# A change to a kernel

A Trainium2 kernel in Tile. Each change is traced through the code before it is run; then its result is given, and at the end why.

## The inputs

From the reference program:

~~~python
D_MODEL = 1024
BATCH = 1
SEQ = 512
DEPTH = 4
N_MIXERS = 3
EXPAND = 2
D_INNER = EXPAND * D_MODEL
POOL_WINDOWS = (2, 4, 8, 16)
N_POOL_GROUPS = len(POOL_WINDOWS)
POOL_GROUP = D_INNER // N_POOL_GROUPS
CONV_WIDTH = 3
N_HEADS = 16
QK_NOPE_DIM = 128
QK_ROPE_DIM = 64
V_HEAD_DIM = D_INNER // N_HEADS
Q_LORA_RANK = 384
KV_LORA_RANK = 256
MLA_IN_DIM = Q_LORA_RANK + KV_LORA_RANK + QK_ROPE_DIM + D_INNER
ATTN_SCALE = (QK_NOPE_DIM + QK_ROPE_DIM) ** -0.5
ROPE_BASE = 10000.0
Q_BLOCK = 128
NORM_EPS = 1e-6
MAX_POS_OFFSET = 1024
N_POOL = (DEPTH + 2) // 3
N_CONV = (DEPTH + 1) // 3
N_MLA = DEPTH // 3
kernel_name = "hybrid_pool_conv_mla_gated_trunk"
_drawn_inputs = setup_inputs
def setup_inputs(seed: int = 0) -> dict:
    key = jax.random.key(seed)
    ks = jax.random.split(key, 20)
    def normal(k, shape, scale):
        return jax.random.normal(k, shape, jnp.float32) * scale
    def gain(k, shape):
        return 1.0 + 0.02 * jax.random.normal(k, shape, jnp.float32)
    x = normal(ks[0], (BATCH, SEQ, D_MODEL), 1.0)
    offset = jax.random.randint(ks[1], (BATCH, 1), 0, MAX_POS_OFFSET, dtype=jnp.int32)
    positions = (offset + jnp.arange(SEQ, dtype=jnp.int32)[None, :]).astype(jnp.int32)
    return {
        "x": x,
        "positions": positions,
        "pool_norm": gain(ks[2], (N_POOL, D_MODEL)),
        "pool_w_in": normal(ks[3], (N_POOL, D_MODEL, 2 * D_INNER), D_MODEL ** -0.5),
        "pool_w_grp": normal(ks[4], (N_POOL, N_POOL_GROUPS, POOL_GROUP, POOL_GROUP), POOL_GROUP ** -0.5),
        "pool_scale": gain(ks[5], (N_POOL, D_INNER)),
        "pool_w_out": normal(ks[6], (N_POOL, D_INNER, D_MODEL), D_INNER ** -0.5),
        "conv_norm": gain(ks[7], (N_CONV, D_MODEL)),
        "conv_w_in": normal(ks[8], (N_CONV, D_MODEL, 4 * D_INNER), D_MODEL ** -0.5),
        "conv_w": normal(ks[9], (N_CONV, CONV_WIDTH, D_INNER), CONV_WIDTH ** -0.5),
        "conv_w_out": normal(ks[10], (N_CONV, D_INNER, D_MODEL), D_INNER ** -0.5),
        "mla_norm": gain(ks[11], (N_MLA, D_MODEL)),
        "mla_w_in": normal(ks[12], (N_MLA, D_MODEL, MLA_IN_DIM), D_MODEL ** -0.5),
        "mla_q_norm": gain(ks[13], (N_MLA, Q_LORA_RANK)),
        "mla_w_q_up": normal(ks[14], (N_MLA, Q_LORA_RANK, N_HEADS * (QK_NOPE_DIM + QK_ROPE_DIM)), Q_LORA_RANK ** -0.5),
        "mla_kv_norm": gain(ks[15], (N_MLA, KV_LORA_RANK)),
        "mla_w_kv_up": normal(ks[16], (N_MLA, KV_LORA_RANK, N_HEADS * (QK_NOPE_DIM + V_HEAD_DIM)), KV_LORA_RANK ** -0.5),
        "mla_w_out": normal(ks[17], (N_MLA, D_INNER, D_MODEL), D_INNER ** -0.5),
        "final_norm": gain(ks[18], (D_MODEL,)),
    }
def setup_inputs(seed=0):
    import zlib
    import numpy as np
    out = dict(_drawn_inputs(seed))
    spreads = {}
    factors = {'pool_scale': 3.72,
     'conv_norm': 2.807,
     'mla_norm': 8.0,
     'mla_q_norm': 8.0,
     'mla_kv_norm': 8.0,
     'final_norm': 2.901}
    for name, (base, spread) in spreads.items():
        noise = np.random.default_rng([zlib.crc32(name.encode()), seed]).standard_normal(out[name].shape)
        drawn = base * np.exp(spread * noise) if base else spread * noise
        out[name] = __import__('jax').numpy.asarray(drawn.astype(out[name].dtype))
    for name, factor in factors.items():
        out[name] = (out[name] * factor).astype(out[name].dtype)
    return out
~~~

## The kernel

This version passes the check below. Parts that the changes do not touch are left out, as marked.

~~~python
from contextlib import ExitStack
import numpy as np
import concourse.bass as bass
import concourse.tile as tile
from concourse import mybir
from concourse._compat import with_exitstack
F32 = mybir.dt.float32
F32R = mybir.dt.float32r
I32 = mybir.dt.int32
AF = mybir.ActivationFunctionType
ALU = mybir.AluOpType
PSUM = bass.MemoryType.PSUM
P = 128
S = 512
D = 1024
DI = 2048
KD = D // P
KI = DI // P
NT = S // P
H = 16
DN = 128
DR = 64
QL = 384
KVL = 256
EPS = 1e-6
SCALE = float((DN + DR) ** -0.5)
WINDOWS = (2, 4, 8, 16)
# ... lines 28 to 34 stand in the diff
PC = {}
_n = 0
for _name, _w in (
    ("pool_norm0", 8), ("pool_norm1", 8), ("conv_norm", 8), ("mla_norm", 8),
    ("q_norm", 3), ("kv_norm", 2), ("pool_scale0", 16), ("pool_scale1", 16),
    ("conv_w", 48),
):
    PC[_name] = (_n, _w)
    _n += _w
NPAR = _n
C_ID, C_MASK, C_INV, C_FREQ, C_SIGN, NCON = 0, 128, 640, 704, 705, 706
@with_exitstack
# ... lines 47 to 55 stand in the diff
    def nm(s):
        cnt[0] += 1
# ... lines 58 to 71 stand in the diff
    nc.scalar.activation(act0, act0, AF.Silu)
    ident = con[:, C_ID : C_ID + P]
    maskw = con[:, C_MASK : C_MASK + S]
    ones = cp.tile([P, P], F32R, name="ones")
# ... lines 76 to 101 stand in the diff
        nc.tensor.matmul(pwarm, dummy[:, :P], dummy, start=True, stop=True)
    def pcol(name, i):
        return par[:, PC[name][0] + i : PC[name][0] + i + 1]
    def split(src, s, eng="act", w=S):
        h, l = ut(s + "h", F32R, w), ut(s + "l", F32R, w)
        if eng == "act":
            nc.scalar.activation(h, src, AF.Copy)
        else:
# ... lines 110 to 121 stand in the diff
        else:
            nc.scalar.activation(h, raw, AF.Copy)
            nc.vector.tensor_tensor(out=l, in0=raw, in1=f(h), op=ALU.subtract)
        return h, l
    def mm3(out, ah, al, bh, bl, first, last):
        nc.tensor.matmul(out, ah, bh, start=first, stop=False)
        nc.tensor.matmul(out, ah, bl, start=False, stop=False)
        nc.tensor.matmul(out, al, bh, start=False, stop=last)
    def mtile(out, wh, wl, xs, k0=0, kn=KD, ktot=KD, stride=P, off=0):
        for k in range(kn):
            c = slice(k * stride + off, k * stride + off + P)
            mm3(out, wh[:, c], wl[:, c], *xs[k0 + k], first=(k0 + k == 0), last=(k0 + k == ktot - 1))
    class Stats:
        def __init__(self, dim, n):
            self.dim, self.n, self.i, self.sum = dim, n, 0, None
        def add(self, t):
            sq = ut("sq")
            nc.scalar.activation(sq, t, AF.Square)
            if self.sum is None:
                self.sum = sq
            else:
                eng = nc.vector if self.i == self.n - 1 else nc.gpsimd
                eng.tensor_tensor(out=self.sum, in0=self.sum, in1=sq, op=ALU.add)
            self.i += 1
            if self.i == self.n:
                self.parts = split(self.sum, "ss")
        def rows(self):
            st = ps("st")
            for t in self.parts:
                nc.tensor.matmul(st, ones, t, start=(t is self.parts[0]), stop=(t is self.parts[1]))
            v = sp.tile([P, NT], F32, tag="sv", name=nm("sv"))
            for i in range(NT):
                d = sp.tile([P, P], F32, tag="sd", name=nm("sd"))
                nc.vector.tensor_tensor_reduce(
                    out=d, in0=st[:, i * P : (i + 1) * P], in1=ident, scale=1.0 / self.dim, scalar=EPS,
                    op0=ALU.mult, op1=ALU.add, accum_out=v[:, i : i + 1],
                )
            r = sp.tile([P, NT], F32, tag="sr", name=nm("sr"))
            nc.gpsimd.tensor_tensor(out=r, in0=v, in1=mhalf, op=ALU.pow)
            return r
        def start(self):
            r = self.rows()
            rh = sp.tile([P, NT], F32R, tag="rh", name=nm("rh"))
            nc.vector.tensor_copy(rh, r)
            nc.vector.tensor_tensor(out=r, in0=r, in1=f(rh), op=ALU.subtract)
            self.dg = []
            for t in (f(rh), r):
                dg = ut("dg", F32R)
                for i in range(NT):
                    nc.vector.tensor_scalar_mul(dg[:, i * P : (i + 1) * P], ident, t[:, i : i + 1])
                self.dg.append(dg)
        def bcast(self):
            pr = ps("pr")
            nc.tensor.matmul(pr, ones, self.dg[0], start=True, stop=False)
            nc.tensor.matmul(pr, ones, self.dg[1], start=False, stop=True)
            R = ut("R")
            nc.scalar.activation(R, pr, AF.Copy)
# ... lines 179 to 242 stand in the diff
                    lo = 2 * d - 1
                    nc.gpsimd.tensor_tensor(out=nx[:, lo:], in0=cur[:, lo:], in1=cur[:, lo - d : S + PAD - d], op=ALU.add)
                    cur, d = nx, 2 * d
                pd = ut("pd")
                nc.vector.scalar_tensor_tensor(out=pd, in0=cur[:, PAD:], scalar=1.0 / w, in1=u[:, PAD:], op0=ALU.mult, op1=ALU.subtract)
                hd = sp.tile([P, PAD], F32, tag="hd", name=nm("hd"))
# ... lines 249 to 259 stand in the diff
                    for e in range(2):
# ... lines 261 to 318 stand in the diff
        ang, n0, nh, t = ut("ang"), ut("n0"), ut("nh"), ut("t")
        sin, cos = cp.tile([P, S], F32, name="sin"), cp.tile([P, S], F32, name="cos")
        ts = nc.vector.tensor_scalar
        nc.vector.tensor_copy(t, pi)
        ts(out=ang, in0=t, scalar1=con[:, C_FREQ : C_FREQ + 1], scalar2=None, op0=ALU.mult)
        mg = 1.5 * 2.0**23
        ts(out=n0, in0=ang, scalar1=float(1 / (2 * np.pi)), scalar2=mg, op0=ALU.mult, op1=ALU.add)
        ts(out=n0, in0=n0, scalar1=mg, scalar2=None, op0=ALU.subtract)
        mh = mg * 2048.0
        ts(out=nh, in0=n0, scalar1=mh, scalar2=None, op0=ALU.add)
        ts(out=nh, in0=nh, scalar1=mh, scalar2=None, op0=ALU.subtract)
        nc.vector.tensor_tensor(out=n0, in0=n0, in1=nh, op=ALU.subtract)
        c1 = 6.28125
        c2 = float(np.float32(round((2 * np.pi - c1) * 2.0**21) / 2.0**21))
        c3 = float(2 * np.pi - c1 - c2)
        r = ang
        for c in (c1, c2, c3):
            for n in (nh, n0):
                nc.vector.scalar_tensor_tensor(out=r, in0=n, scalar=-c, in1=r, op0=ALU.mult, op1=ALU.add)
        pi32 = float(np.nextafter(np.float32(np.pi), np.float32(0)))
        ts(out=r, in0=r, scalar1=pi32, scalar2=-pi32, op0=ALU.min, op1=ALU.max)
        nc.scalar.activation(sin, r, AF.Sin)
        hp = cp.tile([P, 1], F32, name="hp")
        nc.gpsimd.memset(hp, float(np.pi / 2))
        ts(out=t, in0=r, scalar1=-1.0, scalar2=None, op0=ALU.mult)
        nc.vector.tensor_tensor(out=t, in0=t, in1=r, op=ALU.max)
        nc.scalar.activation(cos, t, AF.Sin, scale=-1.0, bias=hp)
        return cos, sin
    def mla_layer(xn, cos, sin):
        win = a["mla_in"]
# ... lines 349 to 362 stand in the diff
            nc.vector.tensor_tensor(out=kr0, in0=kr0, in1=cos, op=ALU.mult)
# ... lines 364 to 374 stand in the diff
            for i, t in enumerate(tiles):
                n = ut("ln")
# ... lines 377 to 394 stand in the diff
        vs, qrs, qk, sm, tt = {}, {}, {}, {}, {}
        hold, last = {}, {}
        def values(g):
            wh, wl = wchunk(wv[g], pool=True)
            for tk in range(NT):
                pv = ps("pv")
                for k in range(2):
                    ts_ = slice(tk * P, (tk + 1) * P)
                    xh, xl = kvl[k]
                    c = slice(k * S, (k + 1) * S)
                    nc.tensor.matmul(pv, xh[:, ts_], wh[:, c], start=(k == 0), stop=False)
                    nc.tensor.matmul(pv, xh[:, ts_], wl[:, c], start=False, stop=False)
                    nc.tensor.matmul(pv, xl[:, ts_], wh[:, c], start=False, stop=(k == 1))
                vs[g, tk] = split(pv, "v")
        def qrope(g):
            wh, wl = wchunk(wq[8 + g], 768, pool=True)
            ab = []
            for e in range(2):
                pa = ps("pa")
                mtile(pa, wh, wl, ql, kn=3, ktot=3, stride=2 * P, off=e * P)
                t = ut("qr")
                nc.scalar.activation(t, pa, AF.Copy)
                ab.append(t)
            A, B = ab
            t1, t2 = ut("t1"), ut("t2")
            nc.vector.tensor_tensor(out=t1, in0=A, in1=cos, op=ALU.mult)
            nc.vector.tensor_tensor(out=t2, in0=B, in1=sin, op=ALU.mult)
            nc.vector.tensor_tensor(out=t1, in0=t1, in1=t2, op=ALU.subtract)
# ... lines 423 to 426 left out
            order = [parts[0], parts[2], parts[1], parts[3]]
            for hh in range(4):
                st = ut("qrs", F32R)
# ... lines 430 to 443 left out
        def scores(h):
# ... lines 445 to 449 left out
            for i in range(NT - 1, -1, -1):
# ... lines 451 to 458 left out
                pt = views[i]
# ... lines 460 to 470 left out
        def turn_p(h):
# ... lines 472 to 475 left out
            for j in range(NT):
                lo = j * P
                pj = ps("pj")
                for i in range(j, NT):
                    nc.tensor.transpose(pj[:, i * P : (i + 1) * P], pts[i][:, lo : lo + P], ident)
                th, tl = views[j]
                nc.scalar.activation(th, pj[:, lo:], AF.Copy)
                nc.vector.tensor_tensor(out=tl, in0=pj[:, lo:], in1=f(th), op=ALU.subtract)
                tt[h].append((th, tl))
        def mix(h):
            po = ps("po")
            dv = slice((h % 4) * P, (h % 4 + 1) * P)
            for j, (th, tl) in enumerate(tt.pop(h)):
                lo = j * P
                vh, vl = vs[h // 4, j]
                nc.tensor.matmul(po[:, lo:], vh[:, dv], th, start=(j == 0), stop=False)
                nc.tensor.matmul(po[:, lo:], vh[:, dv], tl, start=False, stop=False)
                nc.tensor.matmul(po[:, lo:], vl[:, dv], th, start=False, stop=(j == NT - 1))
            nc.vector.tensor_tensor(out=szs[h], in0=po, in1=szs[h], op=ALU.mult)
        ys = []
        def split_y(eng=nc.vector):
            h, l = ut("yh", F32R), ut("yl", F32R)
            t = szs[len(ys)]
            nc.scalar.activation(h, t, AF.Copy)
            eng.tensor_tensor(out=l, in0=t, in1=f(h), op=ALU.subtract)
            ys.append((h, l))
# ... lines 502 to 508 stand in the diff
                if g < 3:
                    if (e, pos) == VALUES_AT[g]:
                        values(g + 1)
                    if (e, pos) == ROTARY_AT[g]:
# ... lines 513 to 522 left out
            if h >= SPLIT_Y_FROM:
                for _ in range(2):
                    split_y(nc.gpsimd)
            if h + 1 == H:
                o0 = ps("o")
                out_half(a["mla_out"], ys, 0, 0, o0, pool=True)
            turn_p(h)
            extra(4)
        mix(H - 1)
        while len(ys) < H:
# ... lines 533 to 576 stand in the diff
    def turn(g):
        for c in range(2):
            pt = ps("xt")
            for q in range(4):
                nc.tensor.transpose(pt[:, q * P : (q + 1) * P], xt[4 * c + q][:, g * P : (g + 1) * P], ident)
# ... lines 582 to 592 stand in the diff
        nc.vector.tensor_tensor(out=t, in0=po, in1=t, op=ALU.add)
# ... lines 594 to 626 stand in the diff
        b = slice(i * P, (i + 1) * P)
# ... lines 628 to 638 stand in the diff
            nc.scalar.activation(fsq[:, c], t[:, c], AF.Square, accum_out=acc)
            nc.vector.scalar_tensor_tensor(out=v, in0=acc, scalar=1.0 / D, in1=v, op0=ALU.mult, op1=ALU.add)
        r = sp.tile([P, 1], F32, tag="fr", name=nm("fr"))
        nc.gpsimd.tensor_tensor(out=r, in0=v, in1=mhalf[:, 0:1], op=ALU.pow)
        for c in range(2):
            if c:
                nc.vector.tensor_tensor(out=t, in0=t, in1=gf[1], op=ALU.mult)
            o = ut("fo")
            if c:
                nc.scalar.activation(o, t, AF.Copy, scale=r)
            else:
                nc.vector.tensor_scalar_mul(o, xtok[i, c], r)
            (nc.scalar if c else nc.sync).dma_start(a["out"][i * P : (i + 1) * P, c * S : (c + 1) * S], o)
def _constants():
    con = np.zeros((P, NCON), np.float32)
    con[:, C_ID : C_ID + P] = np.eye(P, dtype=np.float32)
    q, k = np.arange(P)[:, None], np.arange(P)[None, :]
    con[:, C_MASK + S - P : C_MASK + S] = np.where(k <= q, 0.0, -1e30).astype(np.float32)
    t = np.arange(1, PAD + 1, dtype=np.float32)
    for g, w in enumerate(WINDOWS):
        con[:, C_INV + PAD * g : C_INV + PAD * (g + 1)] = np.float32(1.0) / np.minimum(t, np.float32(w))
    freq = (ROPE_BASE ** (-np.arange(0, DR, 2) / DR)).astype(np.float32)
    con[:, C_FREQ] = np.tile(freq, P // 32)
    con[:, C_SIGN] = np.tile(np.repeat(np.array([-1.0, 1.0], np.float32), 32), 2)
    return con
def _layout(i):
# ... lines 665 to 673 stand in the diff
        "xT": i["x"][0].T,
        "positions": i["positions"],
        "con": _constants(),
        "par": np.concatenate(
            [cols(i["pool_norm"][0]), cols(i["pool_norm"][1]), cols(i["conv_norm"][0]), cols(i["mla_norm"][0]),
# ... lines 679 to 696 stand in the diff
    out["q_up"] = np.concatenate([nope, rot], axis=0)
    kv = i["mla_w_kv_up"][0].reshape(2, P, H, 2, P)
    for n, e in (("k_up", 0), ("v_up", 1)):
        out[n] = kv[:, :, :, e].reshape(2, P, 4, S).transpose(2, 1, 0, 3).reshape(4, P, CH)
    return {k: np.ascontiguousarray(v) for k, v in out.items()}
# ... lines 702 to 708 stand in the diff
        for k, v in arrays.items()
    }
    aps["out"] = nc.dram_tensor("out", (S, D), F32, kind="ExternalOutput").ap()
    with tile.TileContext(nc, schedule_with_timeline_sim=True) as tc:
        trunk_kernel(tc, aps)
    r = _run(nc, [arrays], core_ids=[0])
    return np.asarray(r.results[0]["out"]).reshape(1, S, D)
~~~

## The check

Each version is built for the chip and then run in the instruction-level simulator with its race detector on. The run must end, and the outputs must be finite and agree with the reference within bounds. A version can fail by a data race, a semaphore race, a deadlock, NaN or inf, wrong values, a read of memory that it has not written, or a refusal by the build. The simulator fills memory that was never written with NaN and refuses most reads of bytes that still belong to an earlier tile. Tile gives a tile its slot at its first write; tiles of one tag take their slots in the order in which the code first writes them, while other ready work may be reordered; a deadlock over slots is found when the kernel is built.

## Change 1, to the kernel above

~~~diff
--- before.py
+++ after.py
@@ -28,7 +28,11 @@
 ROPE_BASE = 10000.0
 PAD = 16
 CH = 1024
+HS = S // 2
+KK = KD // 2
 WARM = 8
+NW = 12
+NU = 74
 VALUES_AT = ((0, 3), (2, 0), (2, 0))
 ROTARY_AT = ((2, 1), (1, 1), (1, 1))
 SPLIT_Y_FROM = 10
@@ -47,9 +51,8 @@
 def trunk_kernel(ctx: ExitStack, tc: tile.TileContext, a):
     nc = tc.nc
     cp = ctx.enter_context(tc.tile_pool(name="cp", bufs=1))
-    xp = ctx.enter_context(tc.tile_pool(name="xp", bufs=1))
-    wp = ctx.enter_context(tc.tile_pool(name="wp", bufs=3))
-    up = ctx.enter_context(tc.tile_pool(name="up", bufs=67))
+    wp = ctx.enter_context(tc.tile_pool(name="wp", bufs=NW))
+    up = ctx.enter_context(tc.tile_pool(name="up", bufs=NU))
     sp = ctx.enter_context(tc.tile_pool(name="sp", bufs=4))
     pp = ctx.enter_context(tc.tile_pool(name="pp", bufs=8, space=PSUM))
     cnt = [0]
@@ -58,14 +61,20 @@
         return f"{s}_{cnt[0]}"
     def ut(s, dt=F32, w=S):
         return up.tile([P, S + PAD], dt, tag="u", name=nm(s))[:, :w]
+    def wt(s, dt=F32, w=CH):
+        return wp.tile([P, CH], dt, tag="w", name=nm(s))[:, :w]
+    def halves(t):
+        return t.rearrange("p (a b) -> p a b", b=HS)
+    def twice(t):
+        return t.unsqueeze(1).to_broadcast([P, 2, HS])
     def ps(s):
         return pp.tile([P, S], F32, tag="ps", name=nm(s))
     def f(t):
         return t.bitcast(F32)
     con = cp.tile([P, NCON], F32, name="con")
     par = cp.tile([P, NPAR], F32, name="par")
-    xt = [xp.tile([P, S], F32, name=f"x{m}") for m in range(KD)]
-    dummy = cp.tile([P, S], F32R, name="dummy")
+    xt = [ut("x") for m in range(KD)]
+    dummy = ut("dummy", F32R)
     nc.vector.memset(f(dummy), 0.0)
     act0 = cp.tile([P, 1], F32, name="act0")
     nc.gpsimd.memset(act0, 0.0)
@@ -76,26 +85,22 @@
     nc.gpsimd.memset(f(ones), 1.0)
     mhalf = cp.tile([P, NT], F32, name="mhalf")
     nc.gpsimd.memset(mhalf, -0.5)
-    raw0 = {}
+    def load_pair(src):
+        r, r4, s13 = wt("wr"), ut("wq"), wt("s13")
+        nc.sync.dma_start(r, src[:, :CH])
+        nc.sync.dma_start(r4, src[:, CH + S :])
+        for q in range(2):
+            nc.sync.dma_start(s13[:, q * S : (q + 1) * S], src[:, CH : CH + S])
+        nc.gpsimd.dma_start(s13, src[:, :CH], accum_op=ALU.add)
+        return r, r4, s13
     def load_x(m):
         nc.sync.dma_start(xt[m], a["xT"][m * P : (m + 1) * P, :])
-    def load_w(m, hf):
-        raw0[m, hf] = ut("wr")
-        nc.sync.dma_start(raw0[m, hf], a["pool_in0"][m][:, hf * S : (hf + 1) * S])
     load_x(0)
     nc.sync.dma_start(par, a["par"])
-    load_w(0, 0)
-    load_w(1, 0)
-    for m in range(1, 4):
+    load_x(1)
+    loaded = [load_pair(a["pool_in0"][0])]
+    for m in range(2, KD):
         load_x(m)
-    load_w(0, 1)
-    load_w(1, 1)
-    for m in range(4, KD):
-        load_x(m)
-    raw2 = []
-    for m in (2, 3):
-        raw2.append(wp.tile([P, CH], F32, tag="wr", name=nm("wr")))
-        nc.sync.dma_start(raw2[-1], a["pool_in0"][m])
     nc.sync.dma_start(con, a["con"])
     pwarm = ps("warm")
     for i in range(WARM):
@@ -110,12 +115,10 @@
             nc.vector.tensor_copy(h, src)
         nc.vector.tensor_tensor(out=l, in0=src, in1=f(h), op=ALU.subtract)
         return h, l
-    def wchunk(src, width=CH, pool=False, raw=None):
-        if raw is None:
-            raw = wp.tile([P, CH], F32, tag="wr", name=nm("wr"))[:, :width]
-            nc.sync.dma_start(raw, src)
-        h = wp.tile([P, CH], F32R, tag="wh", name=nm("wh"))[:, :width]
-        l = wp.tile([P, CH], F32R, tag="wl", name=nm("wl"))[:, :width]
+    def wchunk(src, width=CH, pool=False):
+        raw = wt("wr", w=width)
+        nc.sync.dma_start(raw, src)
+        h, l = wt("wh", F32R, width), wt("wl", F32R, width)
         if pool:
             nc.gpsimd.tensor_scalar(out=h, in0=raw, scalar1=1.0, scalar2=1.0, op0=ALU.mult, op1=ALU.mult)
             nc.gpsimd.tensor_tensor(out=l, in0=raw, in1=f(h), op=ALU.subtract)
@@ -179,64 +182,152 @@
             return R
     class XNorm:
         def __init__(self, gain):
-            self.gain, self.xs, self.st = gain, [], Stats(D, KD)
+            self.gain, self.fm, self.st = gain, [], Stats(D, KD)
         def add(self, m, stats=True):
-            g = pcol(self.gain, m)
-            h, l = ut("xh", F32R), ut("xl", F32R)
-            nc.scalar.activation(h, xt[m], AF.Identity, scale=g)
-            nc.vector.scalar_tensor_tensor(out=l, in0=xt[m], scalar=g, in1=f(h), op0=ALU.mult, op1=ALU.subtract)
-            self.xs.append((h, l))
+            if m % 2 == 0:
+                self.xg = wt("xg")
+            nc.scalar.activation(self.xg[:, m % 2 * S : (m % 2 + 1) * S], xt[m], AF.Identity, scale=pcol(self.gain, m))
             if stats:
                 self.st.add(xt[m])
+            if m % 2:
+                self.forms(m // 2)
+        def forms(self, kk):
+            xg, F = self.xg, {}
+            if kk % 2 == 0:
+                self.b21 = ut("b21h", F32R), ut("b21l", F32R)
+            c = slice(kk % 2 * HS, (kk % 2 + 1) * HS)
+            def both(src, names):
+                h, l = ut("fh", F32R), ut("fl", F32R)
+                nc.scalar.activation(halves(h), src, AF.Copy)
+                nc.vector.tensor_tensor(out=halves(l), in0=src, in1=halves(f(h)), op=ALU.subtract)
+                for q, n in enumerate(names):
+                    F[n] = h[:, q * HS : (q + 1) * HS], l[:, q * HS : (q + 1) * HS]
+            both(xg.rearrange("p (a b) -> p a b", b=S)[:, :, HS:], ("B12", "B22"))
+            d1, d2 = ut("d1"), ut("d2")
+            nc.vector.tensor_tensor(out=halves(d1), in0=halves(xg[:, HS : 3 * HS]), in1=twice(xg[:, :HS]), op=ALU.subtract)
+            stt = nc.vector.scalar_tensor_tensor
+            stt(out=d2[:, :HS], in0=d1[:, :HS], scalar=-1.0, in1=xg[:, S : S + HS], op0=ALU.mult, op1=ALU.subtract)
+            stt(out=d2[:, HS:], in0=d2[:, :HS], scalar=-1.0, in1=xg[:, S + HS :], op0=ALU.mult, op1=ALU.subtract)
+            both(halves(d1), ("N1", "T3"))
+            both(halves(d2), ("N2", "T4"))
+            h, l = self.b21[0][:, c], self.b21[1][:, c]
+            nc.scalar.activation(h, xg[:, S : S + HS], AF.Copy)
+            nc.vector.tensor_tensor(out=l, in0=xg[:, S : S + HS], in1=f(h), op=ALU.subtract)
+            F["B21"] = h, l
+            self.fm.append(F)
+    def weights(src, loaded=None):
+        r, r4, s13 = loaded or load_pair(src)
+        def both(t, s, alloc):
+            h, l = alloc(s + "h", F32R), alloc(s + "l", F32R)
+            nc.scalar.activation(h, t, AF.Copy)
+            nc.vector.tensor_tensor(out=l, in0=t, in1=f(h), op=ALU.subtract)
+            return h, l
+        A, A12, S13 = both(r, "a", wt), both(r4, "c", ut), both(s13, "s", wt)
+        s24 = wt("s24")
+        nc.vector.tensor_tensor(out=s24[:, :S], in0=s13[:, :S], in1=r[:, S:], op=ALU.add)
+        nc.vector.tensor_tensor(out=s24[:, S:], in0=s24[:, :S], in1=r4, op=ALU.add)
+        S24 = both(s24, "t", wt)
+        def part(hl, q):
+            return [t[:, q * S : (q + 1) * S] for t in hl]
+        return {"A22": part(A, 0), "A11": part(A, 1), "A12": A12, "S1": part(S13, 0), "S3": part(S13, 1),
+                "S2": part(S24, 0), "S4": part(S24, 1)}
+    def product(pair, w, xf, what, form, out, begin=False, end=False, after=None):
+        wh, wl = w[what]
+        one = None
+        for kk in range(KK):
+            c = slice(kk * P, (kk + 1) * P)
+            xh, xl = xf[kk][form]
+            i = nc.tensor.matmul(out, wh[:, c], xh, start=begin and kk == 0, stop=False, skip_group_check=True)
+            if one is None:
+                one = i.ins
+                if after is not None:
+                    tc.add_manual_dep(one, after.name, mybir.DependencyInfo(mybir.DependencyClass.NoSync, mybir.DependencyReason.DATA), reason="flags")
+            nc.tensor.matmul(out, wh[:, c], xl, start=False, stop=False, skip_group_check=True)
+            nc.tensor.matmul(out, wl[:, c], xh, start=False, stop=end and kk == KK - 1, skip_group_check=True)
+        return one
+    def seven(w, xf):
+        bx, bv = ps("bx"), ps("bv")
+        X, Y, V, Z = bx[:, :HS], bx[:, HS:], bv[:, HS * 0 : HS], bv[:, HS:]
+        ue, ee = ut("ue"), ut("ee")
+        def snap(dst, src):
+            nc.scalar.activation(dst, src, AF.Copy)
+        first = product(0, w, xf, "A11", "B12", X, begin=True)
+        second = product(0, w, xf, "A12", "B22", Z, begin=True)
+        snap(ue[:, HS:], X)
+        product(0, w, xf, "A22", "T4", Y, after=first)
+        product(0, w, xf, "S1", "N1", V, after=second)
+        snap(ee[:, HS:], Y)
+        product(0, w, xf, "S2", "N2", X)
+        snap(ee[:, :HS], V)
+        product(0, w, xf, "S4", "B21", V, end=True)
+        snap(ue[:, :HS], X)
+        product(0, w, xf, "S3", "T3", X, end=True)
+        E, O = ut("E"), ut("O")
+        nc.vector.tensor_tensor(out=E, in0=bv, in1=ue, op=ALU.add)
+        nc.vector.tensor_tensor(out=halves(O), in0=twice(X), in1=halves(ee), op=ALU.add)
+        return E, O
     class Layer:
-        def __init__(self, xn, at=(1, 3)):
+        def __init__(self, xn, at=(1, 2)):
             self.xn, self.R, self.n, self.posts, self.at = xn, None, 0, [], at
-        def tile(self, src, what, post, pt=None, raw=None):
-            if pt is None:
-                wh, wl = wchunk(src, raw=raw)
-                pt = ps(what)
-                mtile(pt, wh, wl, self.xn.xs)
+        def pair(self, src, post, loaded=None):
+            E, O = seven(weights(src, loaded), self.xn.fm)
             self.n += 1
             if self.n == self.at[0]:
                 self.xn.st.start()
-            self.posts.append((post, pt))
+            self.posts.append((post, E, O))
             if self.n == self.at[1]:
                 self.R = self.xn.st.bcast()
+                self.Rn = ut("Rn")
+                nc.scalar.mul(self.Rn, self.R, -1.0)
             if self.R is not None:
-                for fn, t in self.posts:
-                    fn(t)
+                for fn, *t in self.posts:
+                    fn(*t)
                 self.posts = []
-    def out_half(w, ys, m, hf, o, pool=False, after=()):
+    def out_half(w, ys, m, hf, o, pool=False, after=(), alone=False):
         with ExitStack() as es:
             for i in after:
                 es.enter_context(tc.issue_after(i))
             wh, wl = wchunk(w[m, hf], pool=pool)
-        mtile(o, wh, wl, ys, k0=8 * hf, kn=8, ktot=KI)
-    def out_proj(w, ys, gain, o0=None, after=()):
+        if alone:
+            mtile(o, wh, wl, ys, kn=8, ktot=8)
+        else:
+            mtile(o, wh, wl, ys, k0=8 * hf, kn=8, ktot=KI)
+    def split_all(ys):
+        for i, y in enumerate(ys):
+            ys[i] = split(y, "y")
+    def out_part(w, ys, hf, xn=None):
+        split_all(ys)
+        for m in range(KD):
+            o = ps("o")
+            out_half(w, ys, m, hf, o, alone=True)
+            nc.vector.tensor_tensor(out=xt[m], in0=o, in1=xt[m], op=ALU.add)
+            if xn is not None:
+                xn.add(m)
+    def out_proj(w, ys, gain, o0, after=()):
         xn = XNorm(gain)
         for m in range(KD):
-            if m == 0 and o0 is not None:
+            if m == 0:
                 o = o0
             else:
                 o = ps("o")
                 out_half(w, ys, m, 0, o, after=after if m < 2 else ())
-            out_half(w, ys, m, 1, o, pool=m == 0 and o0 is not None)
+            out_half(w, ys, m, 1, o, pool=m == 0)
             nc.vector.tensor_tensor(out=xt[m], in0=o, in1=xt[m], op=ALU.add)
             xn.add(m)
         return xn
     def tmul(dst, src, R):
         nc.vector.tensor_tensor(out=dst, in0=src, in1=R, op=ALU.mult)
-    def pool_layer(j, xn, mid=None, pre=(), at=(1, 3)):
+    def pool_layer(j, xn, half, mid=None, loaded=(), at=(1, 2)):
         win, wg = a[f"pool_in{j}"], a[f"pool_grp{j}"]
         ys = []
         ly = Layer(xn, at)
-        pre, later = list(pre), []
+        loaded, later = list(loaded), []
         for g, w in enumerate(WINDOWS):
             pooled, szs = [], []
-            def post_u(pu):
+            def pool_u(pu, R):
                 u = up.tile([P, S + PAD], F32, tag="u", name=nm("u"))
                 nc.gpsimd.memset(u[:, :PAD], 0.0)
-                tmul(u[:, PAD:], pu, ly.R)
+                tmul(u[:, PAD:], pu, R)
                 cur, d = u, 1
                 while d < w:
                     nx = up.tile([P, S + PAD], F32, tag="u", name=nm("s"))
@@ -249,11 +340,14 @@
                 nc.vector.tensor_tensor(out=hd, in0=cur[:, PAD : 2 * PAD], in1=con[:, C_INV + PAD * g : C_INV + PAD * (g + 1)], op=ALU.mult)
                 nc.vector.tensor_tensor(out=pd[:, :PAD], in0=hd, in1=u[:, PAD : 2 * PAD], op=ALU.subtract)
                 pooled.append(split(pd, "pl"))
-            def post_z(pz):
-                sz = ut("sz")
-                tmul(sz, pz, ly.R)
-                nc.scalar.activation(sz, sz, AF.Silu)
-                szs.append(sz)
+            def post_u(E, O):
+                pool_u(E, ly.R)
+                pool_u(O, ly.Rn)
+            def post_z(E, O):
+                for t, R in ((E, ly.R), (O, ly.Rn)):
+                    tmul(t, t, R)
+                    nc.scalar.activation(t, t, AF.Silu)
+                    szs.append(t)
             def mix(g=g, pooled=pooled, szs=szs):
                 for mm in range(2):
                     wh, wl = wchunk(wg[g, mm])
@@ -261,58 +355,54 @@
                         i = 2 * mm + e
                         pm = ps("pm")
                         mtile(pm, wh, wl, pooled, kn=4, ktot=4, stride=2 * P, off=e * P)
-                        y = ut("y")
+                        y = szs[i]
                         nc.vector.scalar_tensor_tensor(out=y, in0=pm, scalar=pcol(f"pool_scale{j}", 4 * g + i), in1=szs[i], op0=ALU.mult, op1=ALU.mult)
-                        ys.append(split(y, "y"))
-            for i in range(4):
-                ly.tile(win[4 * g + i], "pu", post_u, pre.pop(0) if pre else None, raw2.pop(0) if j == 0 and g == 0 and i >= 2 else None)
-                if i == 1 and later:
+                        ys.append(y)
+                if g % 2:
+                    half(g // 2, ys[-8:])
+            for i in range(2):
+                ly.pair(win[4 * g + i], post_u, loaded.pop(0) if loaded else None)
+                if later and i == 0:
                     later.pop()()
-            for i in range(4):
-                ly.tile(win[KI + 4 * g + i], "pz", post_z)
+            for i in range(2):
+                ly.pair(win[4 * g + 2 + i], post_z)
             later.append(mix)
+            if mid is not None:
+                mid(g)
             if g == 3:
                 later.pop()()
-            if mid is not None:
-                mid(g)
-        return ys
-    def conv_layer(xn):
+    def conv_layer(xn, half):
         win = a["conv_in"]
         ys = []
         ly = Layer(xn)
         R2 = []
         for i in range(KI):
             cur = {}
-            def post_c(pc):
+            def post_ch(c, hn):
                 if not R2:
                     R2.append(ut("R2"))
-                    nc.gpsimd.tensor_tensor(out=R2[0], in0=ly.R, in1=ly.R, op=ALU.mult)
-                cur["t"] = ut("t")
-                tmul(cur["t"], pc, R2[0])
-            def post_h(ph):
+                    nc.gpsimd.tensor_tensor(out=R2[0], in0=ly.R, in1=ly.Rn, op=ALU.mult)
+                tmul(c, c, R2[0])
                 ch = up.tile([P, S + PAD], F32, tag="u", name=nm("ch"))
                 nc.gpsimd.memset(ch[:, :PAD], 0.0)
-                nc.vector.tensor_tensor(out=ch[:, PAD:], in0=ph, in1=cur["t"], op=ALU.mult)
+                nc.vector.tensor_tensor(out=ch[:, PAD:], in0=hn, in1=c, op=ALU.mult)
                 cv = cur["cv"] = ut("cv")
                 cw = [pcol("conv_w", 16 * q + i) for q in range(3)]
-                nc.vector.tensor_scalar_mul(cv, ch[:, PAD - 2 : PAD - 2 + S], cw[0])
+                nc.scalar.activation(cv, ch[:, PAD - 2 : PAD - 2 + S], AF.Identity, scale=cw[0])
                 nc.vector.scalar_tensor_tensor(out=cv, in0=ch[:, PAD - 1 : PAD - 1 + S], scalar=cw[1], in1=cv, op0=ALU.mult, op1=ALU.add)
                 nc.vector.scalar_tensor_tensor(out=cv, in0=ch[:, PAD:], scalar=cw[2], in1=cv, op0=ALU.mult, op1=ALU.add)
-            def post_b(pb):
-                y = cur["y"] = ut("yb")
-                nc.vector.tensor_tensor(out=y, in0=pb, in1=cur["cv"], op=ALU.mult)
+            def post_bz(b, zn):
+                y = cur["cv"]
+                nc.vector.tensor_tensor(out=y, in0=b, in1=y, op=ALU.mult)
                 nc.gpsimd.tensor_tensor(out=y, in0=y, in1=ly.R, op=ALU.mult)
-            def post_z(pz):
-                sz, y = ut("sz"), cur["y"]
-                tmul(sz, pz, ly.R)
-                nc.scalar.activation(sz, sz, AF.Silu)
-                nc.vector.tensor_tensor(out=y, in0=y, in1=sz, op=ALU.mult)
-                ys.append(split(y, "y"))
-            ly.tile(win[KI + i], "pc", post_c)
-            ly.tile(win[2 * KI + i], "ph", post_h)
-            ly.tile(win[i], "pb", post_b)
-            ly.tile(win[3 * KI + i], "pz", post_z)
-        return ys
+                tmul(zn, zn, ly.Rn)
+                nc.scalar.activation(zn, zn, AF.Silu)
+                nc.vector.tensor_tensor(out=y, in0=y, in1=zn, op=ALU.mult)
+                ys.append(y)
+            ly.pair(win[2 * i], post_ch)
+            ly.pair(win[2 * i + 1], post_bz)
+            if i % 8 == 7:
+                half(i // 8, ys[-8:])
     def rope_tables():
         pi = cp.tile([P, S], I32, name="posi")
         nc.sync.dma_start(pi, a["positions"].broadcast_to((P, S)))
@@ -349,14 +439,19 @@
         ly = Layer(xn)
         lat, szs, kr = [], [], []
         skv, sq_ = Stats(KVL, 2), Stats(QL, 3)
-        def post_lat(pl):
-            t = ut("lat")
-            tmul(t, pl, ly.R)
+        def latent(t, R):
+            tmul(t, t, R)
             lat.append(t)
             (skv if len(lat) <= 2 else sq_).add(t)
+        def post_lat(E, O):
+            latent(E, ly.R)
+            latent(O, ly.Rn)
+        def post_lat_kr(E, O):
+            latent(E, ly.R)
+            post_kr(O)
         def post_kr(pl):
-            kr0, ksw = ut("kr0"), ut("ksw")
-            tmul(kr0, pl, ly.R)
+            kr0, ksw = pl, ut("ksw")
+            tmul(kr0, pl, ly.Rn)
             for q in range(4):
                 s = q ^ 1
                 nc.sync.dma_start(ksw[32 * q : 32 * q + 32, :], kr0[32 * s : 32 * s + 32, :])
@@ -364,11 +459,11 @@
             nc.vector.scalar_tensor_tensor(out=ksw, in0=ksw, scalar=con[:, C_SIGN : C_SIGN + 1], in1=sin, op0=ALU.mult, op1=ALU.mult)
             nc.vector.tensor_tensor(out=kr0, in0=kr0, in1=ksw, op=ALU.add)
             kr.extend(split(kr0, "kr"))
-        def post_z(pz):
-            sz = ut("sz")
-            tmul(sz, pz, ly.R)
-            nc.scalar.activation(sz, sz, AF.Silu)
-            szs.append(sz)
+        def post_z(E, O):
+            for t, R in ((E, ly.R), (O, ly.Rn)):
+                tmul(t, t, R)
+                nc.scalar.activation(t, t, AF.Silu)
+                szs.append(t)
         def normed(st, tiles, gain):
             Rl = st.bcast()
             out = []
@@ -377,18 +472,17 @@
                 nc.vector.scalar_tensor_tensor(out=n, in0=t, scalar=pcol(gain, i), in1=Rl, op0=ALU.mult, op1=ALU.mult)
                 out.append(split(n, "ln"))
             return out
-        for m in range(5):
-            ly.tile(win[m], "pl", post_lat)
-        ly.tile(win[5], "pl", post_kr)
-        for i in range(KI - 1):
-            ly.tile(win[6 + i], "pz", post_z)
-            if i == 1:
+        for m in range(2):
+            ly.pair(win[m], post_lat)
+        ly.pair(win[2], post_lat_kr)
+        for i in range(KD - 1):
+            ly.pair(win[3 + i], post_z)
+            if i == 0:
                 skv.start()
+            elif i == 1:
+                sq_.start()
+                kvl = normed(skv, lat[0:2], "kv_norm")
             elif i == 2:
-                sq_.start()
-            elif i == 4:
-                kvl = normed(skv, lat[0:2], "kv_norm")
-            elif i == 5:
                 ql = normed(sq_, lat[2:5], "q_norm")
         krh, krl = kr
         wq, wk, wv = a["q_up"], a["k_up"], a["v_up"]
@@ -502,7 +596,7 @@
         qrope(0)
         values(0)
         stage_a(0)
-        ly.tile(win[6 + KI - 1], "pz", post_z)
+        ly.pair(win[3 + KD - 1], post_z)
         for h in range(H):
             g, e = divmod(h, 4)
             def extra(pos):
@@ -533,44 +627,20 @@
             split_y()
         return ys, o0, [i.ins for i in last.values()]
     xn = XNorm("pool_norm0")
-    w0, pre = {}, [ps("pu") for _ in range(2)]
-    def split_w(m, hf, c, copy):
-        src, (h, l) = raw0[m, hf][:, c], w0[m, hf]
-        copy(h[:, c], src)
-        nc.vector.tensor_tensor(out=l[:, c], in0=src, in1=f(h)[:, c], op=ALU.subtract)
-    for k in range(KD):
-        hf = k // 4
-        c = slice((k % 4) * P, (k % 4 + 1) * P)
-        for m in range(2):
-            if k % 4 == 0:
-                w0[m, hf] = ut("wh", F32R), ut("wl", F32R)
-        if k == 0:
-            split_w(0, 0, slice(0, P), nc.vector.tensor_copy)
-            xn.add(k, stats=False)
-            split_w(1, 0, slice(0, P), nc.vector.tensor_copy)
-            for m in range(2):
-                split_w(m, 0, slice(P, S), nc.vector.tensor_copy if m == 0 else nc.scalar.copy)
-        else:
-            xn.add(k, stats=False)
-            if k == 4:
-                for m in range(2):
-                    split_w(m, 1, slice(0, S), nc.scalar.copy)
-        for m in range(2):
-            wh, wl = w0[m, hf]
-            if k == m == 0:
-                xh, xl = xn.xs[0]
-                nc.tensor.matmul(pre[0], wh[:, c], xh, start=True, stop=False)
-                nc.tensor.matmul(pre[0], wl[:, c], xh, start=False, stop=False)
-                nc.tensor.matmul(pre[0], wh[:, c], xl, start=False, stop=False)
-                continue
-            mm3(pre[m], wh[:, c], wl[:, c], *xn.xs[k], first=(k == 0), last=(k == KD - 1))
+    for m in range(KD):
+        xn.add(m, stats=False)
     for m in range(KD):
         xn.st.add(xt[m])
-    ys = pool_layer(0, xn, pre=pre, at=(5, 6))
-    xn = out_proj(a["pool_out0"], ys, "conv_norm")
-    ys = conv_layer(xn)
+    def halves_of(w, gain):
+        nxt = XNorm(gain)
+        return nxt, lambda hf, ys: out_part(w, ys, hf, nxt if hf else None)
+    nxt, half = halves_of(a["pool_out0"], "conv_norm")
+    pool_layer(0, xn, half, loaded=loaded, at=(2, 3))
+    xn = nxt
+    nxt, half = halves_of(a["conv_out"], "mla_norm")
+    conv_layer(xn, half)
+    xn = nxt
     cos, sin = rope_tables()
-    xn = out_proj(a["conv_out"], ys, "mla_norm")
     ys, o0, after = mla_layer(xn, cos, sin)
     xn = out_proj(a["mla_out"], ys, "pool_norm1", o0, after)
     xtok = {}
@@ -582,11 +652,30 @@
             t = ut("xtok")
             nc.scalar.activation(t, pt, AF.Copy)
             xtok[g, c] = t
-    ys = pool_layer(1, xn, mid=turn)
+    w = a["pool_out1"]
+    def stream(c, hf):
+        pos = [ps("po") for _ in range(NT)]
+        for k in range(8):
+            if k % 2 == 0:
+                wh, wl = wchunk(w[c, 4 * hf + k // 2])
+            d = slice(k % 2 * S, (k % 2 + 1) * S)
+            yh, yl = ys[k]
+            for i in range(NT):
+                b = slice(i * P, (i + 1) * P)
+                mm3(pos[i], yh[:, b], yl[:, b], wh[:, d], wl[:, d], k == 0, k == 7)
+        return pos
+    def last_half(hf, tiles):
+        split_all(tiles)
+        ys[:] = tiles
+        if hf == 0:
+            for c in range(2):
+                for i, po in enumerate(stream(c, 0)):
+                    nc.vector.tensor_tensor(out=xtok[i, c], in0=po, in1=xtok[i, c], op=ALU.add)
+    ys = []
+    pool_layer(1, xn, last_half, mid=lambda g: [turn(2 * g + q) for q in range(2)] if g < 2 else None)
     gf = [ut("gf") for _ in range(2)]
     for c in range(2):
         nc.scalar.dma_start(gf[c], a["final_norm"][:, c * S : (c + 1) * S].broadcast_to((P, S)))
-    w = a["pool_out1"]
     ssq = sp.tile([P, 2 * NT + 1], F32, tag="ssq", name="ssq", bufs=1)
     def finish(i, c, po):
         t = xtok[i, c]
@@ -594,33 +683,16 @@
         sq = ut("fsq")
         nc.scalar.activation(sq, t, AF.Square, accum_out=ssq[:, 2 * i + c : 2 * i + c + 1])
         nc.gpsimd.tensor_tensor(out=t, in0=t, in1=gf[c], op=ALU.mult)
-    def token_tile(pos, half, i):
-        if half == 0 or i < NT - 1:
-            return [(pos[i], slice(0, S))]
-        return [(pos[i + q][:, : S // 2], slice(q * (S // 2), (q + 1) * (S // 2))) for q in range(2)]
-    def stream(half, kn):
-        pos = [ps("po") for _ in range(NT)]
-        if half == 1:
-            pos.append(ps("po"))
-        for k in range(kn):
-            if k % 2 == 0:
-                wh, wl = wchunk(w[half, k // 2])
-            c = slice(k % 2 * S, (k % 2 + 1) * S)
-            yh, yl = ys[k]
-            for i in range(NT):
-                b = slice(i * P, (i + 1) * P)
-                for o, d in token_tile(pos, half, i):
-                    mm3(o, yh[:, b], yl[:, b], wh[:, c][:, d], wl[:, c][:, d], k == 0, k == KI - 1)
-        return pos
-    pos = stream(0, KI)
-    for i in range(NT):
-        finish(i, 0, pos[i])
-    KS = 8
-    pos = stream(1, KS)
+    def token_tile(i):
+        if i < NT - 1:
+            return [(ps("po"), slice(0, S))]
+        return [(ps("po")[:, :HS], slice(q * HS, (q + 1) * HS)) for q in range(2)]
+    for i, po in enumerate(stream(0, 1)):
+        finish(i, 0, po)
     wres = {}
-    for kk in range(KS // 2, KI // 2):
-        raw = wp.tile([P, CH], F32, tag="wr", name=nm("wr"))
-        nc.sync.dma_start(raw, w[1, kk])
+    for kk in range(4):
+        raw = wt("wr")
+        nc.sync.dma_start(raw, w[1, 4 + kk])
         for e in range(2):
             wres[2 * kk + e] = split(raw[:, e * S : (e + 1) * S], "w")
     for i in range(NT):
@@ -628,11 +700,11 @@
         t = xtok[i, 1]
         v = sp.tile([P, 1], F32, tag="fv", name=nm("fv"))
         nc.vector.tensor_scalar(out=v, in0=ssq[:, 2 * i : 2 * i + 1], scalar1=1.0 / D, scalar2=EPS, op0=ALU.mult, op1=ALU.add)
-        for q, (po, c) in enumerate(token_tile(pos, 1, i)):
-            for k in range(KS, KI):
+        for q, (po, c) in enumerate(token_tile(i)):
+            for k in range(8):
                 yh, yl = ys[k]
                 wh, wl = wres[k]
-                mm3(po, yh[:, b], yl[:, b], wh[:, c], wl[:, c], False, k == KI - 1)
+                mm3(po, yh[:, b], yl[:, b], wh[:, c], wl[:, c], k == 0, k == 7)
             nc.vector.tensor_tensor(out=t[:, c], in0=po, in1=t[:, c], op=ALU.add)
             fsq = ut("fsq")
             acc = ssq[:, 2 * i + 1 + q : 2 * i + 2 + q]
@@ -665,9 +737,13 @@
     i = {k: np.asarray(v) for k, v in i.items()}
     def cols(v):
         return v.reshape(-1, P).T
-    def w_in(w):
+    def w_pair(w):
         k, n = w.shape
-        return w.reshape(k // P, P, n // P, P).transpose(2, 1, 0, 3).reshape(n // P, P, k)
+        t = w.reshape(k // P // 2, 2, P, n // P // 2, 2, P).transpose(3, 4, 1, 2, 0, 5)
+        t = np.stack([t[:, 1, 1], t[:, 0, 0], t[:, 1, 0], t[:, 0, 1]], axis=2)
+        return t.reshape(n // P // 2, P, 2 * k)
+    def order(w, tiles):
+        return np.concatenate([w[:, t * P : (t + 1) * P] for t in tiles], axis=1)
     def w_out(w):
         return w.reshape(2, 8, P, 8, P).transpose(3, 0, 2, 1, 4).reshape(8, 2, P, CH)
     out = {
@@ -679,18 +755,18 @@
              cols(i["mla_q_norm"][0]), cols(i["mla_kv_norm"][0]), cols(i["pool_scale"][0]), cols(i["pool_scale"][1]),
              *[cols(i["conv_w"][0][q]) for q in range(3)]], axis=1),
         "final_norm": i["final_norm"][None, :],
-        "conv_in": w_in(i["conv_w_in"][0]),
+        "conv_in": w_pair(order(i["conv_w_in"][0], [q * KI + t for t in range(KI) for q in (1, 2, 0, 3)])),
         "conv_out": w_out(i["conv_w_out"][0]),
         "mla_out": w_out(i["mla_w_out"][0]),
         "pool_out0": w_out(i["pool_w_out"][0]),
         "pool_out1": i["pool_w_out"][1].reshape(8, 2, P, 2, S).transpose(3, 0, 2, 1, 4).reshape(2, 8, P, CH),
     }
     for j in range(2):
-        out[f"pool_in{j}"] = w_in(i["pool_w_in"][j])
+        out[f"pool_in{j}"] = w_pair(order(i["pool_w_in"][j], [KI * q + 4 * g + t for g in range(4) for q in range(2) for t in range(4)]))
         out[f"pool_grp{j}"] = i["pool_w_grp"][j].reshape(4, 4, P, 2, 2 * P).transpose(0, 3, 2, 1, 4).reshape(4, 2, P, CH)
     w = i["mla_w_in"][0]
     rope = w[:, QL + KVL : QL + KVL + DR]
-    out["mla_in"] = w_in(np.concatenate([w[:, QL : QL + KVL], w[:, :QL], rope, rope, w[:, QL + KVL + DR :]], axis=1))
+    out["mla_in"] = w_pair(np.concatenate([w[:, QL : QL + KVL], w[:, :QL], rope, rope, w[:, QL + KVL + DR :]], axis=1))
     q = i["mla_w_q_up"][0].reshape(3, P, H, DN + DR)
     nope = q[..., :DN].reshape(3, P, 8, 2 * P).transpose(2, 1, 0, 3).reshape(8, P, 768)
     rot = q[..., DN:].reshape(3, P, 4, 4, 2, 32).transpose(2, 1, 0, 4, 3, 5).reshape(4, P, 768)
@@ -702,7 +778,7 @@
 def kernel(**inputs):
     import concourse.bacc as _bacc
     from concourse.bass_utils import run_bass_kernel_spmd as _run
-    nc = _bacc.Bacc("TRN2", target_bir_lowering=False, num_devices=1)
+    nc = _bacc.Bacc("TRN2", target_bir_lowering=False, num_devices=1, dynamic_dma_scratch_size=8192)
     arrays = {f"in_{k}": v for k, v in _layout(inputs).items()}
     aps = {
         k[3:]: nc.dram_tensor(k, v.shape, mybir.dt.from_np(v.dtype), kind="ExternalInput").ap()
~~~

### Trace

1. Hunks in order.
   - Constants: adds `HS`=256, `KK`=4, `NW`=12, `NU`=74.
   - Pools: drops `xp`. `wp` gets one tag "w" with 12 slots, and "u" goes from 67 to 74 slots. `xt` and `dummy` move into "u".
   - Loads: `load_pair` makes three "w" tiles, with an accumulating DMA.
   - `wchunk`: raw, h and l all take tag "w".
   - `XNorm.forms`, `weights`, `product`, `seven`: seven-product block scheme in banks `bx`, `bv`.
   - `Layer.pair`, `out_part`: tiles in pairs, output projection by halves.
   - Pool, conv and latent posts work on E and the negated O, in place.
   - `mla_layer`: 11 pairs. The last one is still issued after `qrope(0)`, `values(0)`, `stage_a(0)`.
   - Tail: `stream`, `last_half`, `token_tile`. `_layout`: `w_pair`, `order`. DMA scratch becomes 8192.

2. Layout. The transpose gives (pair, out parity, k parity, P, kk, P), and the stack is A22, A11, A21, A12. Columns are 4*512 = 2048 = 2k. `load_pair` reads `src[:, :CH]` = A22|A11, `src[:, CH + S :]` = A12, and A21 twice into `s13`. The DMA then adds A22|A11, so S1 = A21+A22 and S3 = A21+A11. `s24` gives S2 = S1+A11 and S4 = S2+A12. Shapes agree.

3. Are the signs consistent? N1 = B12-B11, T3 = B21-B11, N2 = B11-B12-B21, T4 = -N2-B22.
   - E left = S1·N1 + S4·B21 + A11·B12 + S2·N2. The A21 and A22 terms cancel, leaving A11·B11 + A12·B21.
   - E right = A12·B22 + A11·B12.
   - O left = A11·B12 + S2·N2 + S3·T3 + S1·N1 = -(A21·B11 + A22·B21).
   - O right = -(A21·B12 + A22·B22).

   `ly.Rn` removes the minus. In conv, c is E and h is O, so `R2` = R*Rn fits, and `post_bz` uses R for b and Rn for z.

4. PSUM flags. X starts `bx` and Z starts `bv`. Only those two starts occur, and `after=first` / `after=second` queue Y and V behind them. The Trainium skill's PSUM page states that a start clears the bits of the whole 2 KiB bank and a later write without it overwrites where the bit is clear. Y and V therefore begin fresh, and X keeps accumulating after its snapshots. Closed by the two `after=` arguments.

5. DMA accumulate: `nc.gpsimd.dma_start(s13, ..., accum_op=ALU.add)` is on the gpsimd queue, where accumulation is allowed, with fp32 on both sides. It overlaps the two earlier writes of `s13`, and the dependency tracking supplies the waits. Closed.

6. SBUF bytes per partition: "u" 74*2112 = 156288 and "w" 12*4096 = 49152, together 205440. `cp`: 2824+468+512+16+4 plus posi, sin, cos 6144 and hp 4 = 9972. `sp`: sd 2048, hd 256, and the small tags about 960 after padding. The sum is about 218.7 K. The limit is 229376-8192 = 221184, so the printed tiles fit with under 3 KiB to spare, if the scratch argument is per-partition bytes like the 16 KiB default.

7. "w" slots. `weights` holds r, r4, s13, ah, al, sh, sl, s24, th, tl = 10, and at start-up `xg` adds 1 to the three loaded. 12 is enough.

8. "u" slots, pool layer 0. `xt` is 8. Per kk, `both` runs three times with two tiles each = 6, so 24 over four kk. `b21` is two tiles at kk=0 and two at kk=2 = 4. Forms are therefore 28. At `mix(0)` during g=1: 8+28+2 (R, Rn) + pooled 8+4 + szs 4 = 54. At half 0: 8+28+2+4+16 = 58 plus a few temporaries. Under 74. At half 1 the old forms are dead and the new 28 replace them, which also fits.

9. "u" slots, conv: 8+28+3 (R, Rn, R2) + ys 8 or splits 16 + about 10 temporaries, under 74.

10. "u" slots, mla, at the point after `for i in range(KD - 1)` (7 trips, 14 E/O tiles kept in `szs`).
    - `xt`: 8, needed by the later `out_proj`.
    - Forms: 28, needed by the delayed `ly.pair(win[3 + KD - 1], post_z)`.
    - `szs`: 14, needed by `mix`.
    - R and Rn: 2, needed by the delayed `post_z`.
    - `krh, krl`: 2.
    - `ql`: 3*2 = 6. `kvl`: 2*2 = 4.

    Total 64. Before the change the same point had no `xt` in "u" and 16 xs tiles: 16+15+1+2+6+4 = 44 of 67.

11. Next comes `qrope(0)`. Its loop `for hh in range(4): st = ut("qrs", F32R)` takes four tiles. `qrs` is a dict and `qrope` is called once per four heads, so they stay until scores: 68. `values(0)` runs four trips of `vs[g, tk] = split(pv, "v")`, eight tiles read only by `mix`: 76. That exceeds 74 before `stage_a(0)` takes anything. Its body is left out, and so is the rest of `qrope`.

12. Could any of the 64 leave early, by the scheduler hoisting the delayed pair? Its weights need `A12` as `both(r4, "c", ut)`, and those "u" tiles are first written after the "v" tiles, since first writes of one tag keep code order.
    - B12/B22 tiles wait on A12·B22.
    - N2/T4 tiles wait on S2·N2, which writes X after `snap(ue[:, HS:], X)`, and `ue` is a later "u" tile.
    - N1/T3 tiles wait on S3·T3, and `b21` waits on S4·B21. Both are behind snapshots into later "u" tiles.

    No form tile is released. R and Rn wait for E/O, also later "u" tiles.

13. Could scores or `mix(0)` release "qrs" or "v"? `mix(0)` needs all of j=0..3 of `vs[0, j]`, hence the eighth "v" tile, which is one of those that cannot get a slot. `xt` is released only past `out_proj` and the final turn, and `ql`, `kvl` serve later groups. The wait closes on itself.

14. Does the count hinge on an unseen line? If the left-out lines released `kr` early, 74 would be full and the pair's "c" tiles would still find no slot. A very short life for "qrs" would go against its use per four heads.

15. Tail: `xtok` 8, ys 16, wres 16, gf 2, small temporaries. It fits.

16. Weighing. Algebra, flags, layout and byte total hold. The fault is slot demand on tag "u" around `values(0)`: at least 76 tiles live at once against 74, with every release behind a later first write. It does not depend on the schedule and would be found as a slot deadlock at build. The remaining doubts are the unseen body of `qrope` and the narrow space total.

Verdict before the run: it deadlocks (chance of passing: 12 in 100).

### Result

The version deadlocked.

~~~text
DeadlockException: Deadlock detected!
Tile vh_1714_9940 (needed by I-9942, InstActivation from kernel.py::113) is waiting for a slot of tag 'u' of pool 'up' (bufs=74); all of that tag's slots are held by E_1535_8964, E_1563_9118, E_1599_9289, E_1628_9439, E_1646_9566, E_1664_9693, E_1682_9820, O_1536_8965, O_1564_9119, O_1600_9290, O_1629_9440, O_1647_9567, O_1665_9694, O_1683_9821, R_1487_8679, Rn_1488_8681, b21h_1365_8072, b21h_1405_8258, b21l_1366_8073, b21l_1406_8259, fh_1367_8074, fh_1371_8083, fh_1373_8087, fh_1386_8166, fh_1390_8175, fh_1392_8179, fh_1407_8260, fh_1411_8269, fh_1413_8273, fh_1428_8356, fh_1432_8365, fh_1434 [cut]
If the tiles on a line above must be live at the same time, raise bufs= for their tag or give some of them another tag.
  line 788, in kernel: with tile.TileContext(nc, schedule_with_timeline_sim=True) as tc:
~~~

## Trying a fix

Steps 10 to 12 found this. The unplaced `vh_1714_9940` is a "v" half in `values(0)`. Seven E, seven O, `R_1487_8679`, `Rn_1488_8681` and the listed b21 and fh forms hold slots among 74, kept for the later `ly.pair(win[3 + KD - 1], post_z)`. The holder list is cut.

~~~diff
--- before.py
+++ after.py
@@ -33,5 +33,5 @@
 WARM = 8
 NW = 12
-NU = 74
+NU = 75
 VALUES_AT = ((0, 3), (2, 0), (2, 0))
 ROTARY_AT = ((2, 1), (1, 1), (1, 1))
@@ -405,5 +405,5 @@
                 half(i // 8, ys[-8:])
     def rope_tables():
-        pi = cp.tile([P, S], I32, name="posi")
+        pi = ut("posi", I32)
         nc.sync.dma_start(pi, a["positions"].broadcast_to((P, S)))
         ang, n0, nh, t = ut("ang"), ut("n0"), ut("nh"), ut("t")
@@ -594,8 +594,8 @@
             eng.tensor_tensor(out=l, in0=t, in1=f(h), op=ALU.subtract)
             ys.append((h, l))
+        ly.pair(win[3 + KD - 1], post_z)
         qrope(0)
         values(0)
         stage_a(0)
-        ly.pair(win[3 + KD - 1], post_z)
         for h in range(H):
             g, e = divmod(h, 4)
~~~

The last pair now peaks near 64 + 6 = 70 "u" tiles, then frees 28 forms, `R` and `Rn`. That leaves 36 held of 75, so 39 free, the same as 28 of 67 before the change. Short-lived `posi` gives back 2048 bytes against 2112 for the slot, 64 more in all. Left-out attention lines may still need more slots, and numerics, accumulating DMA and PSUM flags have not yet run. Chance of passing: 66 in 100.

The patched version passed the check.

The run bears out that reading the forms before the value tiles, together with the two smaller edits, removes the deadlock in the check; no chip ran it. The text before the run is wrong in one point: the seven E and seven O tiles are kept in `szs` for `mix`, as step 10 says. Of the tiles it names, only the forms, `R` and `Rn` are kept for the last pair. The patch cures the slot deadlock and gives up only the last pair's late place in the code, after `stage_a(0)`. `NU = 75` and the moved `posi` were not tested alone, so neither is proven necessary; they answer a possible need in left-out attention lines.

## Why change 1 failed

The rule, from the check's own terms, is that tiles of one tag get slots in the code order of their first writes, so a reader that needs a later slot cannot release earlier tiles until the first writes in between have their slots. Before the change the late tile kept only 16 xs tiles and `R`, and `xt` lay outside the tag: 44 of 67 slots at that point, which left room for "qrs", "v" and more.

On a chip. The build stops while the instructions are being ordered, so no program exists and nothing reaches a chip.

The trace in hindsight. The verdict was right, by the right cause. Steps 10 to 12 decided it.

Step 1 is false in "`load_pair` makes three "w" tiles": `ut("wq")` takes tag "u", so it makes two. Step 1 is also too wide in saying that the pool, conv and latent posts work in place: `pool_u` writes its product into a new tile `u`, and `post_ch` writes into a new `ch`. Step 7 is false in "r, r4, s13, ah, al, sh, sl, s24, th, tl = 10": without `r4` it is 9. Its "three loaded" is two. None of these touches the verdict.

Steps 11 and 14 leaned on the left-out rest of `qrope` and on "qrs" staying live; the deadlock agrees with that. The deadlock message says nothing about the narrow byte total of step 6. The patched version needs 64 bytes more by the same count and was built, which supports the step's reading that the smaller scratch makes the room.

To carry over. When operands grow and long-lived tiles move into a shared tag, recount the live tiles at every call deferred past other first writes. Then check whether the last reader of the old tiles itself needs a later slot of that tag.
